# A change to a kernel

A Trainium2 kernel in Tile. Each change is traced through the code before it is run; then its result is given, and at the end why.

## The inputs

From the reference program:

~~~python
D_MODEL = 1024
BATCH = 1
SEQ = 256
DEPTH = 2
D_FF = 2816
DEEPNORM_ALPHA = (2.0 * DEPTH) ** 0.25
DEEPNORM_BETA = (8.0 * DEPTH) ** -0.25
LN_EPS = 1e-5
RMS_EPS = 1e-6
CONV_K = 4
GDN_QK_HEADS = 4
GDN_V_HEADS = 8
GDN_DK = 128
GDN_DV = 128
GDN_CHUNK = 64
GDN_QK_W = GDN_QK_HEADS * GDN_DK
GDN_V_W = GDN_V_HEADS * GDN_DV
GDN_CONV_DIM = 2 * GDN_QK_W + GDN_V_W
SSD_D_INNER = D_MODEL
SSD_HEADDIM = 64
SSD_HEADS = SSD_D_INNER // SSD_HEADDIM
SSD_GROUPS = 2
SSD_STATE = 128
SSD_CHUNK = 128
SSD_CONV_DIM = SSD_D_INNER + 2 * SSD_GROUPS * SSD_STATE
HYB_IN = GDN_CONV_DIM + GDN_V_W + 2 * GDN_V_HEADS + SSD_D_INNER + SSD_CONV_DIM + SSD_HEADS
HYB_OUT = GDN_V_W + SSD_D_INNER
NSA_HEADS = 16
NSA_GROUPS = 2
NSA_DK = 64
NSA_DV = 64
ROPE_DIM = NSA_DK // 4
ROPE_THETA = 500000.0
CMP_LEN = 32
CMP_STRIDE = 16
CMP_HIDDEN = 256
SEL_LEN = 64
SEL_TOPK = 8
SEL_LOCAL = 2
FORCE_SCORE = 1e4
WINDOW = 512
Q_BLOCK = 128
kernel_name = 'hybrid_gdn_ssd_nsa_macaron_deepnorm'
~~~

The reference program's inputs, by name, type and shape:

~~~text
x: float32 [1, 256, 1024]
positions: int32 [1, 256]
ln_g: float32 [2, 3, 1024]
ln_b: float32 [2, 3, 1024]
ffn_w_in: float32 [2, 2, 1024, 5632]
ffn_w_out: float32 [2, 2, 2816, 1024]
hyb_w_in: float32 [1, 1024, 5664]
gdn_conv_w: float32 [1, 4, 2048]
gdn_a_log: float32 [1, 8]
gdn_dt_bias: float32 [1, 8]
gdn_norm_w: float32 [1, 128]
ssd_conv_w: float32 [1, 4, 1536]
ssd_conv_b: float32 [1, 1536]
ssd_a_log: float32 [1, 16]
ssd_dt_bias: float32 [1, 16]
ssd_d: float32 [1, 16]
ssd_norm_w: float32 [1, 1024]
hyb_w_out: float32 [1, 2048, 1024]
nsa_w_in: float32 [1, 1024, 1840]
nsa_cmp_pos: float32 [1, 2, 32, 64]
nsa_cmp_w1: float32 [1, 2, 2048, 256]
nsa_cmp_w2: float32 [1, 2, 256, 64]
nsa_w_out: float32 [1, 1024, 1024]
~~~

## The kernel

This version passes the check below. Parts that the changes do not touch are left out, as marked.

~~~python
import math
from contextlib import ExitStack
import numpy as np
import concourse.bass as bass
import concourse.tile as tile
from concourse import mybir
F32 = mybir.dt.float32
F32R = mybir.dt.float32r
I32 = mybir.dt.int32
AF = mybir.ActivationFunctionType
OP = mybir.AluOpType
AX = mybir.AxisListType.X
AX2 = mybir.AxisListType.XY
PSUM = bass.MemoryType.PSUM
P = 128
T = 256
D = 1024
KD = D // P
DFF = 2816
ALPHA = (2.0 * 2) ** 0.25
LN_EPS = 1e-5
RAW, M4 = 4, 36
CAPS = {
    "raw": (RAW, "SB"), "m4": (M4, "SB"), "x": (2, "SB"),
    "cv": (3, "SB"),
    "ps": (2, bass.MemoryType.PSUM), "mp": (2, bass.MemoryType.PSUM), "acc": (4, bass.MemoryType.PSUM),
}
QUOTAS = {"M": None, "S": (8, 8), "Z": (4, 4), "L": (4, 4), "G": (4, 4), "P": (5, 5), "Q": (5, 5), "W": (12, 24)}
KEPT = ("L", "G")
SHARE = {"tensor": 1.0}
NSA_SB = (("acc",), ("acc", "ps"), ("ps",), ("ps",))
FIRST_BASE, FIRST_STEP, FIRST_X = 36, (2, 2), 1024
CATCH = 1
W_HYB, W_NSA = (60.0, 140.0, 25.0, 40.0, 15.0), (70.0, 60.0, 40.0, 20.0)
KEEP_WARM = 5500
def H3(t, h):
    return t.rearrange("p (h t) -> p h t", h=h)
DEBUG = None
TRACE = None
class Tl:
    def __init__(self, tag, shape, dtype, name, stream, quota, space):
        self.tag, self.shape, self.dtype, self.name = tag, list(shape), dtype, name
        self.stream, self.quota, self.space = stream, quota, space
        self.real = None
        self.acc = []
        self.left = 0
        self.end = 0.0
        self.order = None
        self.slot_free = None
    def view(self):
        n = 1
        for s in self.shape[1:]:
            n *= s
        return V(self, (), 0, self.shape[0], np.arange(n, dtype=np.int32).reshape(self.shape[1:]), self.dtype)
class V:
    def __init__(self, t, chain, p0, p1, ids, dtype):
        self.t, self.chain, self.p0, self.p1, self.ids, self.dtype = t, chain, p0, p1, ids, dtype
    @property
    def shape(self):
        return [self.p1 - self.p0] + list(self.ids.shape)
    def _new(self, step, ids, p0=None, p1=None, dtype=None):
        return V(self.t, self.chain + (step,), self.p0 if p0 is None else p0, self.p1 if p1 is None else p1, ids,
                 dtype or self.dtype)
    def __getitem__(self, key):
        k = key if isinstance(key, tuple) else (key,)
        a, b, st = k[0].indices(self.p1 - self.p0)
        assert st == 1
        return self._new(("get", key), self.ids[k[1:]], self.p0 + a, self.p0 + b)
    def rearrange(self, pat, **sizes):
        def toks(s):
            out, cur = [], None
            for w in s.replace("(", " ( ").replace(")", " ) ").split():
                if w == "(":
                    cur = []
                elif w == ")":
                    out.append(cur)
                    cur = None
                elif cur is None:
                    out.append([w])
                else:
                    cur.append(w)
            return out
        left, right = (toks(s) for s in pat.split("->"))
        assert left[0] == right[0] and len(left[0]) == 1
        dims = {}
        for grp, n in zip(left[1:], self.ids.shape, strict=True):
            known = 1
            free = None
            for w in grp:
                if w in sizes:
                    dims[w] = sizes[w]
                    known *= sizes[w]
                else:
                    assert free is None
                    free = w
            if free is not None:
                dims[free] = n // known
        names = [w for g in left[1:] for w in g]
        x = self.ids.reshape([dims[w] for w in names])
        x = x.transpose([names.index(w) for g in right[1:] for w in g])
        shape = []
        for g in right[1:]:
            n = 1
            for w in g:
                n *= dims[w]
            shape.append(n)
        return self._new(("re", pat, sizes), x.reshape(shape))
    def to_broadcast(self, shape):
        return self._new(("bc", list(shape)), np.broadcast_to(self.ids, shape[1:]))
    def bitcast(self, dt):
        return self._new(("bit", dt), self.ids, dtype=dt)
    def real(self):
        x = self.t.real
        for s in self.chain:
            if s[0] == "get":
                x = x[s[1]]
            elif s[0] == "re":
                x = x.rearrange(s[1], **s[2])
            elif s[0] == "bc":
                x = x.to_broadcast(s[1])
            else:
                x = x.bitcast(s[1])
        return x
class Op:
    __slots__ = ("eng", "fn", "args", "kw", "idx", "prio", "cost", "table", "deps", "succ", "ndep", "ready", "start",
                 "end", "alloc", "dense", "alts", "tiles", "nbytes", "quad", "port")
class Plan:
    SEM = 150.0
    LAT = {"tensor": dict(tensor=0.0, vector=197.0, scalar=197.0, gpsimd=224.0, sync=250.0),
           "vector": dict(tensor=202.0, vector=127.0, scalar=165.0, gpsimd=155.0, sync=120.0),
           "scalar": dict(tensor=217.0, vector=152.0, scalar=131.0, gpsimd=170.0, sync=150.0),
           "gpsimd": dict(tensor=203.0, vector=100.0, scalar=150.0, gpsimd=112.0, sync=150.0)}
    LATE = 84.0
    SWITCH = 1300.0
    def __init__(self):
        self.ops = []
        self.tiles = []
        self.base = 0
        self.gate = None
        for e in ("tensor", "vector", "scalar", "gpsimd", "sync"):
            setattr(self, e, _Eng(self, e))
    def tile(self, tag, shape, dtype, name, stream="", quota=None, space="SB"):
        t = Tl(tag, shape, dtype, name, stream, quota, space)
        self.tiles.append(t)
        return t.view()
    def add(self, eng, fn, args, kw, alts=None):
        op = Op()
        op.eng, op.fn, op.args, op.kw, op.idx = eng, fn, args, kw, len(self.ops)
# ... lines 149 to 194 left out
    def price(self, op, eng, fn, args, kw):
        def n(a):
            return a.ids.size
        ps = lambda a: isinstance(a, V) and a.t.space == bass.MemoryType.PSUM
        if eng == "tensor":
# ... lines 200 to 202 left out
            N, M = r.ids.size, l.ids.size
# ... lines 204 to 212 left out
        N = n(args[0]) if isinstance(args[0], V) else n(args[1])
        if isinstance(args[1] if len(args) > 1 else None, V):
            N = max(N, n(args[1]))
# ... lines 216 to 239 left out
    def latency(self, op, eng, to):
        late = eng == "tensor" and not op.quad and op.args[1].dtype != F32R and op.args[2].ids.size <= P
        return self.LAT[eng][to] + (self.LATE if late and to != "tensor" else 0.0)
    @staticmethod
    def quadrant(op):
        l, r = op.args[1:3]
        return l.p1 - l.p0 <= 64 or (op.fn != "transpose" and l.dtype != F32R and l.ids.size <= 64)
    @staticmethod
    def port(eng, fn, args):
        if eng == "gpsimd":
            return fn in ("tensor_tensor", "tensor_copy") and args[-1] is not OP.pow
        if eng != "vector":
            return False
        sb = [isinstance(a, V) and a.t.space == "SB" for a in args]
        if fn == "tensor_tensor":
            return sb[1] and sb[2]
        if fn == "scalar_tensor_tensor":
            return sb[1] and sb[3]
        return fn in ("tensor_copy", "tensor_scalar") and sb[0] and sb[1]
    TURN = 150.0
    TABLES = {"Exp": "exp", "Silu": "silu", "Sin": "silu"}
    def order(self, caps):
# ... lines 262 to 290 left out
        recent = []
        order = []
        left = len(ops)
        def pending_before(tag, stream, idx):
            for k, q in queues.items():
                if k[0] == tag and k[1] != stream and k[1] not in KEPT and heads[k] < len(q) and q[heads[k]].order < idx:
                    return True
            return False
        def release_ready(op):
            for e in [op.eng] + [a[0] for a in (op.alts or [])]:
                ready[e].append(op)
        def try_alloc(key):
            q = queues[key]
            while heads[key] < len(q):
                t = q[heads[key]]
                wait = blocked[key].get(id(t))
                if not wait:
                    return
                fs = free_slots[t.tag]
                if not fs:
                    return
                if t.quota is not None:
                    small, big = t.quota
                    lim = small if pending_before(t.tag, t.stream, t.order) else big
                    if live[key] >= lim:
                        return
                i = min(range(len(fs)), key=lambda j: fs[j])
                t.slot_free = fs.pop(i)
                live[key] += 1
                heads[key] += 1
                del blocked[key][id(t)]
                granted.append(t)
                for op in wait:
# ... lines 324 to 327 left out
        def try_tag(tag):
            n = -1
            while n != len(granted):
                n = len(granted)
                for k in queues:
                    if k[0] == tag:
                        try_alloc(k)
        def deps_done(op):
            for t in list(op.alloc or []):
                if t.slot_free is not None:
                    op.alloc.remove(t)
                    op.ready = max(op.ready, t.slot_free)
            if op.alloc:
                for t in op.alloc:
                    blocked[(t.tag, t.stream)].setdefault(id(t), []).append(op)
                for tag in {t.tag for t in op.alloc}:
                    try_tag(tag)
            else:
                release_ready(op)
# ... lines 347 to 430 left out
    def emit(self, tc, pools, order):
        nc = tc.nc
        count = 0
        with tc.manual_schedule():
            for eng, fn, args, kw in order:
                def res(a):
                    nonlocal count
                    if not isinstance(a, V):
                        return a
                    t = a.t
                    if t.real is None:
                        pool, bufs = pools[t.tag]
                        count += 1
                        t.real = pool.tile(t.shape, t.dtype, name=f"{t.name}_{count}", tag=t.tag)
                    return a.real()
                r = getattr(getattr(nc, eng), fn)(*[res(a) for a in args], **{k: res(a) for k, a in kw.items()})
                if DEBUG is not None:
                    DEBUG(r, eng, fn, args)
class _Eng:
    def __init__(self, plan, name):
        self._plan, self._name = plan, name
    def __getattr__(self, fn):
        return lambda *args, **kw: self._plan.add(self._name, fn, args, kw)
class _Gate:
    def __init__(self, plan, idx):
        self.plan, self.idx = plan, idx
    def __enter__(self):
        self.plan.gate = self.idx
    def __exit__(self, *a):
        self.plan.gate = None
class K:
    NT = 2
    LAG = 5
    def __init__(self, plan, ins, caps):
        self.nc = self.plan = plan
        self.i = ins
        self.caps = caps
        self.consts()
    def one(self, shape, name, dtype=F32, bufs=1):
        tag = "c_" + name
        self.caps.setdefault(tag, (bufs, "SB"))
        return self.plan.tile(tag, shape, dtype, name, stream="")
    def sm(self, shape, name, bufs=1, dtype=F32):
        n = 1
        for s in shape[1:]:
            n *= s
        if self.arena is None or self.arena[1] + n > 1024:
            self.arena = [self.m4(1024, "arena"), 0]
        t, o = self.arena
        self.arena[1] += n
        v = t[:shape[0], o:o + n]
        if dtype != F32:
            v = v.bitcast(dtype)
        if len(shape) > 2:
            names = "abcdef"[:len(shape) - 1]
            v = v.rearrange(f"p ({' '.join(names)}) -> p {' '.join(names)}", **dict(zip(names, shape[1:])))
        return v
    def m4(self, n, name, stream="M", dtype=F32):
        quota = QUOTAS[stream]
        return self.plan.tile("m4", [P, 1024], dtype, name, stream=stream, quota=quota)[:, :n]
    def pair(self, name):
        t = self.plan.tile("cv", [P, 2 * T], F32, name)
        return t[:, :T], t[:, T:]
    def bank(self, tag):
        return self.plan.tile(tag, [P, 512], F32, tag, space=bass.MemoryType.PSUM)
    def consts(self):
        nc = self.nc
        self.ones = self.one([P, P], "ones")
        nc.gpsimd.memset(self.ones, 1.0)
        def sel(name, op, cm, cj):
            m = self.one([P, P], name)
            nc.gpsimd.affine_select(m, self.ones, pattern=[[cj, P]], compare_op=op, fill=0.0, base=0,
                                    channel_multiplier=cm)
            return m
        self.zeros = self.one([P, P], "zeros")
        nc.gpsimd.memset(self.zeros, 0.0)
        self.ident = sel("ident", OP.is_equal, 1, -1)
        self.m_le = sel("m_le", OP.is_ge, -1, 1)
        self.m_lt = sel("m_lt", OP.is_gt, -1, 1)
        self.m_gt = sel("m_gt", OP.is_gt, 1, -1)
        self.m_gtr = self.one([P, P], "m_gtr", F32R)
        self.copy(self.m_gtr, self.m_gt)
        self.mhalf = self.one([P, 1], "mhalf")
        nc.vector.memset(self.mhalf, -0.5)
    def copy(self, out, in_):
        self.plan.add("scalar", "activation", (out, in_, AF.Copy), {}, alts=[("vector", "tensor_copy", (out, in_), {})])
    def zero(self, t):
        n = int(t.ids.size) // P
        if len(t.shape) == 3:
            t = t.rearrange("p a b -> p (a b)")
        self.nc.sync.dma_start(H3(t, n), self.zeros[:, None, :].to_broadcast([P, n, P]))
    def split(self, hi, lo, src):
        self.copy(hi, src)
        self.nc.vector.tensor_tensor(lo, src, hi.bitcast(F32), OP.subtract)
    def unit(self, srcs, parts):
        raw = self.plan.tile("raw", [P, 2048], F32, "raw", stream="W")
        for dst, src in srcs:
            self.nc.sync.dma_start(dst(raw), src)
        out = []
        for f in parts:
            v = f(raw)
            n = int(v.ids.size)
            shape = v.shape
            hi = self.m4(n, "whi", "W", F32R)
            lo = self.m4(n, "wlo", "W", F32R)
            if len(shape) == 3:
                hi, lo = (t.rearrange("p (a b) -> p a b", a=shape[1]) for t in (hi, lo))
            self.split(hi, lo, v)
            out.append((hi, lo))
        return out
    def unit_cols(self, w, c0, n):
        v3 = lambda r: r[:, :KD * n].rearrange("p (k n) -> p k n", k=KD)
        parts = [lambda r, e=e: v3(r)[:, :, e * P:(e + 1) * P] for e in range(n // P)]
        return self.unit([(v3, w[:, :, c0:c0 + n])], parts)
    def unit_rows(self, w, k0, nk, c0, n):
        v3 = lambda r: r[:, :nk * n].rearrange("p (k n) -> p k n", k=nk)
        g = min(nk, 1024 // n)
        out = self.unit([(v3, w[:, k0:k0 + nk, c0:c0 + n])],
                        [lambda r, e=e: v3(r)[:, e:e + g, :] for e in range(0, nk, g)])
        return [(hi[:, k, :], lo[:, k, :]) for hi, lo in out for k in range(g)]
    def tok_weights(self, w, c0, n):
        nk = 2048 // n
        out = []
        for k0 in range(0, KD, nk):
            out += self.unit_rows(w, k0, min(nk, KD), c0, n)
        return out
    def pair_weights(self, w, c0, c1, n):
        out = []
        for k0 in range(0, KD, 4):
            raw = self.plan.tile("raw", [P, 2048], F32, "raw", stream="W")
# ... lines 561 to 573 left out
    def mm3(self, out, a, b, start, stop):
        (ah, al), (bh, bl) = a, b
        mm = self.nc.tensor.matmul
        mm(out, ah, bh, start=start, stop=False)
        mm(out, ah, bl, start=False, stop=False)
        mm(out, al, bh, start=False, stop=stop)
    def new_x(self, name="x"):
        t = self.plan.tile("x", [P, KD, 2, 2, P], F32R, "x", stream="")
        return [t[:, :, 0], t[:, :, 1], t]
    def transpose_half(self, x, b, h, q, scale=None, c0=None):
        nc = self.nc
        c0 = q * 512 if c0 is None else c0
# ... lines 586 to 596 left out
    def xk(self, x, k):
        return tuple(x[e][:, k].rearrange("p b t -> p (b t)") for e in range(2))
    def xb(self, x, b, k):
        return x[0][:, k, b, :], x[1][:, k, b, :]
    def proj_two(self, x, w):
        ps = self.bank("ps")
        mm = self.nc.tensor.matmul
        for k in range(KD):
            mm(ps, w[0][:, k, :], x[2][:, k].rearrange("p h b t -> p (h b t)"), start=k == 0, stop=False)
        for k in range(KD):
            mm(ps[:, :T], w[1][:, k, :], self.xk(x, k)[0], start=False, stop=k == KD - 1)
        return ps
    def add_two(self, out, ps):
        self.nc.scalar.activation(out, ps[:, T:], AF.Copy)
        self.nc.vector.tensor_tensor(out, ps[:, :T], out, OP.add)
    def proj_steps(self, x, w, ps):
        for k in range(KD):
            self.mm3(ps, (w[0][:, k, :], w[1][:, k, :]), self.xk(x, k), k == 0, k == KD - 1)
            yield
# ... lines 616 to 636 left out
    def proj_tok(self, x, b, w, ps):
        for _ in self.proj_tok_steps(x, b, w, ps):
            pass
    def proj_tok_steps(self, x, b, w, ps):
        mm = self.nc.tensor.matmul
        for k in range(KD):
            xh, xl = self.xb(x, b, k)
            mm(ps, xh, w[k][0], start=k == 0, stop=False)
            mm(ps, xl, w[k][0], start=False, stop=False)
            yield
        for k in range(KD):
            mm(ps, self.xb(x, b, k)[0], w[k][1], start=False, stop=k == KD - 1)
            if k % 2:
                yield
    def late(self):
        return _Gate(self.plan, self.mark)
    def ln_params(self, l, j):
        g = self.m4(D, "lng", "W")
        bb = self.m4(D, "lnb", "W")
        for t, n in ((g, 'ln_g'), (bb, 'ln_b')):
            self.nc.sync.dma_start(t, self.i[n][l, j:j + 1, :].partition_broadcast(P).rearrange("p a d -> p (a d)"))
        return g, bb
    def layer_norm(self, b, acc, s, gb, x, last):
        nc, V = self.nc, self.nc.vector
# ... lines 661 to 680 left out
    def scale_h(self, b):
        for c in range(2):
            s = slice(c * 512, (c + 1) * 512)
            self.nc.scalar.activation(self.ah[b][:, s], self.ah[b][:, s], AF.Copy, scale=ALPHA)
    def out_terms(self, acc, terms, first, last, then):
        n = len(terms)
        def go(b, f, c):
            st, w = terms[f]
            cs = slice(c * 512, (c + 1) * 512)
            self.mm3(acc[b][c], st(b), (w[0][:, cs], w[1][:, cs]), first and f == 0, last and f == n - 1)
# ... lines 691 to 701 left out
    def accs(self):
        return [[self.bank("acc") for c in range(2)] for b in range(2)]
    def ffn(self, l, j, x, then):
# ... lines 705 to 707 left out
        acc = self.accs()
        NF = DFF // P
        NT = 1 if self.first else self.NT
        pairs = {}
        def gtiles(f):
            if f // 2 not in pairs:
                pairs[f // 2] = self.m4(1024, "g", "G", F32R).rearrange("p (a t) -> p a t", a=4)
            v = pairs[f // 2]
            return v[:, f % 2 * 2, :], v[:, f % 2 * 2 + 1, :]
        def out_mm(b, f, g, wo, cols=range(2)):
            for c in cols:
                cs = slice(c * 512, (c + 1) * 512)
                bs = slice(b * P, (b + 1) * P)
                self.mm3(acc[b][c], (g[0][:, bs], g[1][:, bs]), (wo[0][:, cs], wo[1][:, cs]), f == 0, f == NF - 1)
# ... lines 722 to 759 left out
        def flush(keep):
            while len(todo) > keep:
                f, g, wo = todo.pop(0)
                out_mm(0, f, g, wo)
                if f >= NF - self.LAG:
                    late.append((f, g, wo))
                else:
                    out_mm(1, f, g, wo)
# ... lines 768 to 800 left out
    def row(self, n, name, srcs):
        t = self.sm([P, n], name)
        o = 0
        for s in srcs:
            m = s.shape[-1]
            with self.late():
                self.nc.sync.dma_start(t[:, o:o + m], s.partition_broadcast(P).rearrange("p a d -> p (a d)"))
            o += m
        return t
    def level_masks(self):
        nc = self.nc
        lm = self.sm([P, 2, 32], "lm")
        for lev in (4, 5):
            n = 1 << lev
            nb = 32 // n
            for c in range(2):
                v = lm[c * 64:(c + 1) * 64, lev - 4, :].rearrange("p (j i) -> p j i", i=n)
                o = self.ones[c * 64:(c + 1) * 64, :32].rearrange("p (j i) -> p j i", i=n)
                nc.gpsimd.affine_select(v, o, pattern=[[-2 * n, nb], [0, n]], compare_op=OP.is_ge, fill=0.0,
                                        base=-n, channel_multiplier=1)
                nc.gpsimd.affine_select(v, v, pattern=[[2 * n, nb], [0, n]], compare_op=OP.is_ge, fill=0.0,
                                        base=2 * n - 1, channel_multiplier=-1)
        hm = self.sm([P, 2], "hm")
        nc.vector.tensor_reduce(hm, self.ident.rearrange("p (q a c) -> p a q c", a=2, c=16), AX2, OP.add)
        return lm, hm
    def conv_tile(self, ps, cw, off, n, c, bias, dst):
        nc = self.nc
        w = lambda k: cw[:, off + k * n + c:off + k * n + c + 1]
        cv, src = self.pair("cv")
        nc.scalar.activation(src, ps, AF.Copy)
        if bias is None:
            nc.scalar.activation(cv, src, AF.Copy, scale=w(3))
        else:
            nc.scalar.activation(cv, src, AF.Identity, scale=w(3), bias=bias)
        for d in (1, 2, 3):
            nc.vector.scalar_tensor_tensor(cv[:, d:], src[:, :T - d], w(3 - d), cv[:, d:], OP.mult, OP.add)
        nc.scalar.activation(dst, cv, AF.Silu)
    def sigmoid(self, dst, src):
        V = self.nc.vector
        V.tensor_scalar(dst, src, -1.0, 87.0, OP.mult, OP.min)
        self.nc.scalar.activation(dst, dst, AF.Exp)
        V.tensor_scalar(dst, dst, 1.0, None, OP.add)
        V.reciprocal(dst, dst)
    def decays(self, g, dst, stream, bank):
        nc = self.nc
        for q in range(2):
            bm = self.m4(1024, "bm", stream, F32R).rearrange("p (e h t) -> p e h t", e=2, h=4)
            for e in range(2):
                nc.gpsimd.affine_select(bm[:, e], g[e][:, q * 4:q * 4 + 4, None].to_broadcast([P, 4, P]),
                                        pattern=[[0, 4], [1, P]], compare_op=OP.is_ge, fill=0.0, base=0,
                                        channel_multiplier=-1)
            ps = self.bank(bank)
            for e in range(2):
                nc.tensor.matmul(ps, self.m_gtr, bm[:, e].rearrange("p h t -> p (h t)"), start=e == 0, stop=e == 1)
            nc.scalar.activation(dst[:, q * 4:q * 4 + 4, :], H3(ps, 4), AF.Exp)
    def z_gate(self, x, w_in, c0, zs):
        ws = [self.tok_weights(w_in, c0 + c * 512, 512) for c in range(2)]
        for b in range(2):
            for c in range(2):
                ps = self.bank("ps")
                self.proj_tok(x, b, ws[c], ps)
                self.nc.scalar.activation(zs[b][:, c * 512:(c + 1) * 512], ps, AF.Silu)
    def z_gate_steps(self, x, w_in, c0, zs, gated):
        for c in range(2):
            w = self.tok_weights(w_in, c0 + c * 512, 512)
            for b in range(2):
                ps = self.bank("ps")
                for k in range(KD):
                    self.mm3(ps, self.xb(x, b, k), w[k], k == 0, k == KD - 1)
                    yield
                z = zs[b][:, c * 512:(c + 1) * 512]
                self.nc.scalar.activation(z, ps, AF.Copy)
                self.nc.scalar.activation(z, z, AF.Silu)
            gated.append(c)
    def hybrid(self, x, then):
        self.arena = None
        nc, i = self.nc, self.i
        V = nc.vector
# ... lines 879 to 881 left out
        two = lambda t: t.rearrange("p (h r) -> p h r", r=2)
# ... lines 883 to 906 left out
        ps = self.bank("ps")[:32, :T]
# ... lines 908 to 914 left out
        sm = self.sm([P, 2, 32], "smg")
        self.copy(sm, H3(pt[:, :64], 2))
        nc.scalar.activation(rate, rate, AF.Exp)
        beta = self.sm([P, 2, 8], "beta")
        self.sigmoid(beta, sm[:, :, 0:8])
# ... lines 920 to 924 left out
        V.scalar_tensor_tensor(t1, xs, -1.0, xs, OP.mult, OP.max)
        nc.scalar.activation(t1, t1, AF.Exp, scale=-1.0)
        V.tensor_scalar(t2, t1, 2.0, None, OP.add)
        V.reciprocal(t2, t2)
        V.tensor_tensor(t1, t1, t2, OP.mult)
        V.tensor_tensor(t2, t1, t1, OP.mult)
        V.tensor_scalar(sp, t2, 2.0 / 19, 2.0 / 17, OP.mult, OP.add)
        for n in (15, 13, 11, 9, 7, 5, 3, 1):
            V.tensor_tensor(sp, sp, t2, OP.mult)
            V.tensor_scalar(sp, sp, 2.0 / n, None, OP.add)
        V.tensor_tensor(sp, sp, t1, OP.mult)
        V.scalar_tensor_tensor(sp, xs, 0.0, sp, OP.max, OP.add)
        g = self.sm([P, 2, 24], "g24")
        V.scalar_tensor_tensor(g, sp, -1.0, rate[:, None, :].to_broadcast([P, 2, 24]), OP.mult, OP.mult)
        gh, gl = (self.sm([P, 2, 24], n, dtype=F32R) for n in ("gh", "gl"))
        V.tensor_copy(gh, g)
        V.tensor_tensor(gl, g, gh.bitcast(F32), OP.subtract)
        g2 = [gh, gl]
        pg = self.bank("mp")
        gf = g.rearrange("p b h -> p (b h)")
        for n, m in enumerate((self.m_le, self.m_gt, self.ones)):
            nc.tensor.matmul(pg[:, n * 48:(n + 1) * 48], m, gf, start=True, stop=True)
        E = self.sm([P, 3, 2, 24], "E")
        nc.scalar.activation(E.rearrange("p a b h -> p (a b h)"), pg[:, :144], AF.Exp)
        eg, ek = E[:, 0], E[:, 1]
        kT = H3(self.m4(1024, "kT"), 4)
        qT = H3(self.m4(1024, "qT"), 4)
        def gdn_conv(dests, banks=("ps", "ps")):
            for n in range(0, len(dests), 2):
                w = self.unit_cols(w_in, dests[n][0] * P, 256)
                for e in range(2):
                    c, dst = dests[n + e]
                    ps = self.bank(banks[e])[:, :T]
                    yield from self.proj_steps(x, w[e], ps)
                    self.conv_tile(ps, cw, 0, 16, c, None, dst)
        for _ in gdn_conv([(4 + n, kT[:, n, :]) for n in range(4)] + [(n, qT[:, n, :]) for n in range(4)], ("ps", "acc")):
            pass
        pn = self.bank("mp")[:64, :T]
        for n, src in enumerate((kT, qT)):
            sq = H3(self.m4(1024, "sq"), 4)
            nc.scalar.activation(sq, src, AF.Square)
            for h in range(4):
                o, c = n * 4 + h, h % 2
                nc.tensor.matmul(pn[c * 32:(c + 1) * 32], one_of[:, 31 - o:63 - o], sq[:, h, :],
                                 start=n == 0 and h < 2, stop=n == 1 and h > 1, tile_position=(0, c * 32))
        snT = self.sm([64, T], "snT")
        self.copy(snT, pn)
        pn = self.bank("mp")
        for b in range(2):
            nc.tensor.transpose(pn[:, b * 64:(b + 1) * 64], snT[:, b * P:(b + 1) * P], self.ident[:64, :64])
# ... lines 975 to 977 left out
        for c in range(2):
            V.tensor_scalar(ss.rearrange("p b n (h two) -> p two b (n h)", two=2)[:, c],
                            H3(pn[:, :128], 2)[:, :, c * 33:c * 33 + 8].rearrange("p b (o two) -> p two b o", two=2)[:, 0],
                            1e-6, None, OP.add)
        nc.gpsimd.tensor_tensor(fl(rn), fl(ss), self.mhalf.to_broadcast([P, 16]), OP.pow)
# ... lines 983 to 987 left out
        V.tensor_scalar(rq, rn[:, :, 1, :], 128.0 ** -0.5, None, OP.mult)
        bp = self.sm([P, 2, 8], "bp")
        for b in range(2):
            V.tensor_tensor(two(bp[:, b, :]), two(beta[:, b, :]), rk2[:, b, :, None].to_broadcast([P, 4, 2]), OP.mult)
        bcT = xT = snw = None
        oT, blk, vts = [None, None], [], [None, None]
        over, turned, gated = [], [], []
        def delta():
            for b in range(2):
                tb = slice(b * P, (b + 1) * P)
                DT = H3(self.m4(1024, f"DT{b}"), 8)
                self.decays([t[:, b, 0:8] for t in g2], DT, "M", "acc")
                pk, pq = self.bank("acc"), self.bank("acc")
                for h in range(4):
                    nc.tensor.matmul(pk[:, h * P:(h + 1) * P], kT[:, h, tb], kT[:, h, tb], start=True, stop=True)
                    nc.tensor.matmul(pq[:, h * P:(h + 1) * P], kT[:, h, tb], qT[:, h, tb], start=True, stop=True)
                kq = self.m4(1024, "kq")
                km, qm = H3(kq[:, :512], 4), H3(kq[:, 512:], 4)
                V.tensor_tensor(km, H3(pk, 4), self.m_lt[:, None, :].to_broadcast([P, 4, P]), OP.mult)
                V.tensor_tensor(qm, H3(pq, 4), self.m_le[:, None, :].to_broadcast([P, 4, P]), OP.mult)
                AT = H3(self.m4(1024, f"AT{b}"), 8)
                yield
                for h in range(8):
                    V.scalar_tensor_tensor(AT[:, h, :], DT[:, h, :], bp[:, b, h:h + 1], km[:, h // 2, :], OP.mult, OP.mult)
                d4 = DT.rearrange("p (h r) t -> p h r t", r=2)
                V.tensor_tensor(d4, d4, qm[:, :, None, :].to_broadcast([P, 4, 2, P]), OP.mult)
                blk.append(dict(attnT=DT, AT=AT))
            QS = [slice(32 * Q, 32 * Q + 32) for Q in range(4)]
            sw = [self.m4(1024, f"sw{n}") for n in range(2)]
            z5 = lambda t: t.rearrange("p (r a b h) -> p r a b h", r=16, a=2, b=2)
            a4 = lambda t: t.rearrange("p (r a c) -> p r a c", r=16, a=2)
            Z, Zt = sw[0][:, :512], sw[0][:, 512:]
            Ab, W, tmp = (sw[1][:, o:o + 256].rearrange("p (r c) -> p r c", c=16) for o in (512, 768, 0))
            self.zero(W)
            nc.gpsimd.affine_select(W, W, pattern=[[1, 16], [-1, 16]], compare_op=OP.not_equal, fill=1.0, base=0,
                                    channel_multiplier=0)
            for b in range(2):
                yield
                for Q in range(4):
                    self.copy(z5(Z)[QS[Q], :, :, b, :].rearrange("p r a h -> p h a r"),
                              blk[b]['AT'][QS[Q], :, QS[Q]].rearrange("p h (a r) -> p h a r", a=2))
            V.transpose(Zt, Z)
            V.tensor_scalar(Ab, a4(Zt)[:, :, 0, :], hm[:, 0:1], None, OP.mult)
            V.scalar_tensor_tensor(Ab, a4(Zt)[:, :, 1, :], hm[:, 1:2], Ab, OP.mult, OP.add)
            for j in range(15):
                u = tmp[:, j + 1:, :j + 1]
                V.tensor_tensor(u, Ab[:, j + 1:, j, None].to_broadcast([P, 15 - j, j + 1]),
                                W[:, j, None, :j + 1].to_broadcast([P, 15 - j, j + 1]), OP.mult)
                V.tensor_tensor(W[:, j + 1:, :j + 1], W[:, j + 1:, :j + 1], u, OP.subtract)
                yield
            for e in range(2):
                V.tensor_scalar(a4(Z)[:, :, e, :], W, hm[:, e:e + 1], None, OP.mult)
            V.transpose(Zt, Z)
            for b, d in enumerate(blk):
                Y = H3(self.m4(1024, f"Y{b}"), 8)
                self.zero(Y)
                XT = self.m4(1024, f"XT{b}")
# ... lines 1045 to 1058 left out
            CP = [slice(0, 64), slice(64, 128)]
# ... lines 1060 to 1111 left out
            S = None
            neg = self.sm([P, 8], "neg")
            V.tensor_scalar(neg, eg[:, 1, 0:8], -1.0, None, OP.mult)
            for b, d in enumerate(blk):
# ... lines 1116 to 1138 left out
                if b == 0:
                    S = H3(self.m4(1024, "S"), 8)
# ... lines 1141 to 1148 left out
            for b, d in enumerate(blk):
# ... lines 1150 to 1187 left out
                turned.append(b)
        def space():
            nonlocal bcT, xT, snw
            vT = [H3(self.m4(1024, f"vT{n}"), 4) for n in range(2)]
# ... lines 1192 to 1220 left out
        def gate():
            yield from self.z_gate_steps(x, w_in, 3088, zs, gated)
        def space2():
# ... lines 1224 to 1226 left out
            for q in range(2):
                while len(over) <= q:
                    yield 'wait'
                cols = slice(q * 512, (q + 1) * 512)
                hs = slice(8 + q * 8, 16 + q * 8)
                xds, ys = (self.m4(1024, f"{n}{q}", "S").rearrange("p (b c) -> p b c", b=2) for n in ("xdt", "y"))
                S0 = None
                for b in range(2):
                    tb = slice(b * P, (b + 1) * P)
                    xdt, y = xds[:, b], ys[:, b]
                    yield
                    pt = self.bank("mp")
                    for c in range(4):
                        nc.tensor.transpose(pt[:, c * P:(c + 1) * P], xT[q][:, c, tb], self.ident)
                    V.tensor_tensor(hv(xdt), hv(pt), sp[:, b, hs, None].to_broadcast([P, 8, 64]), OP.mult)
                    V.tensor_tensor(hv(y), hv(pt), dsk[:, q * 8:q * 8 + 8, None].to_broadcast([P, 8, 64]), OP.mult)
                    pc = self.bank("mp")
                    nc.tensor.matmul(pc[:, :P], bcT[:, q, tb], bcT[:, 2 + q, tb], start=True, stop=True)
                    cb = self.sm([P, P], "cb", bufs=2)
                    V.tensor_tensor(cb, pc[:, :P], self.m_le, OP.mult)
                    G = H3(self.m4(1024, "G", "S"), 8)
                    yield
                    self.decays([t[:, b, 8 + q * 8:16 + q * 8] for t in g2], G, "S", "mp")
                    V.tensor_tensor(G, G, cb[:, None, :].to_broadcast([P, 8, P]), OP.mult)
                    yield
                    ps = self.bank("mp")
                    for h in range(8):
                        nc.tensor.matmul(ps[:, h * 64:(h + 1) * 64], G[:, h, :], xdt[:, h * 64:h * 64 + 64], start=True, stop=True)
                    V.tensor_tensor(y, y, ps, OP.add)
                    if b == 1:
                        yield
                        po = self.bank("mp")
                        nc.tensor.matmul(po, bcT[:, 2 + q, tb], S0, start=True, stop=True)
                        t = self.m4(512, "yo", "S")
                        V.tensor_tensor(hv(t), hv(po), eg[:, 1, hs, None].to_broadcast([P, 8, 64]), OP.mult)
                        V.tensor_tensor(y, y, t, OP.add)
                    else:
                        V.tensor_tensor(hv(xdt), hv(xdt), ek[:, 0, hs, None].to_broadcast([P, 8, 64]), OP.mult)
                        S0 = self.m4(512, "S0", "S")
                        yield
                        pt = self.bank("mp")
                        nc.tensor.transpose(pt[:, :P], bcT[:, q, tb], self.ident)
                        bt = self.sm([P, P], "bt")
                        self.copy(bt, pt[:, :P])
                        yield
                        ps = self.bank("mp")
                        nc.tensor.matmul(ps, bt, xdt, start=True, stop=True)
                        self.copy(S0, ps)
                    while len(gated) <= q:
                        yield 'wait'
# ... lines 1277 to 1288 left out
        acc = []
# ... lines 1290 to 1308 left out
    def rope_tables(self):
        nc, V = self.nc, self.nc.vector
# ... lines 1311 to 1328 left out
        M = 1.5 * 2.0 ** 23
        self.cs = []
# ... lines 1331 to 1346 left out
    def tt(self, out, a, b, op):
        self.plan.add("gpsimd", "tensor_tensor", (out, a, b, op), {}, alts=[("vector", "tensor_tensor", (out, a, b, op), {})])
    def rope(self, x, b, heads):
        c, s = (t[:, b, None, :].to_broadcast([P, heads, 8]) for t in self.cs)
        x1, x2 = x[:, :, 0:8], x[:, :, 8:16]
        tmp = self.sm([P, 4, 8, 8], "rtmp", bufs=2)
        a, d, e, f = (tmp[:, n, :heads, :] for n in range(4))
        self.tt(a, x1, c, OP.mult)
        self.tt(d, x2, s, OP.mult)
        self.tt(e, x2, c, OP.mult)
        self.tt(f, x1, s, OP.mult)
        self.tt(x1, a, d, OP.subtract)
        self.tt(x2, e, f, OP.add)
    def nsa(self, x, then):
        self.arena = None
        nc, i = self.nc, self.i
        V = nc.vector
        w_in = i['nsa_w_in'][0].rearrange("(k p) n -> p k n", p=P)
        BIG = 2.0 ** 100
# ... lines 1366 to 1378 left out
        def chunk(r):
            out = []
            for k0, nk in ((0, 6), (6, 2)):
                v3 = lambda t, nk=nk: t[:, :nk * 280].rearrange("p (k n) -> p k n", k=nk)
                ks = slice(k0, k0 + nk)
                parts = self.unit([(lambda t, v3=v3: v3(t)[:, :, 0:256], w_in[:, ks, 1280 + r * 256:1536 + r * 256]),
                                   (lambda t, v3=v3: v3(t)[:, :, 256:280], w_in[:, ks, 1792 + r * 24:1816 + r * 24])],
                                  [lambda t, v3=v3, e=e: v3(t)[:, e:min(e + 3, nk), :] for e in range(0, nk, 3)])
                out += [(hi[:, k, :], lo[:, k, :]) for hi, lo in parts for k in range(hi.shape[1])]
            return out
# ... lines 1389 to 1392 left out
        def kv(b):
            for r in range(2):
                ps = self.bank("ps")
                yield from self.proj_tok_steps(x, b, ws[r], ps[:, :280])
                nc.scalar.activation(ktok[:, b, r, :, 0, :], H3(ps[:, :128], 2), AF.Copy)
                self.copy(vtok[:, b, r, :], ps[:, 128:256])
                self.copy(gat[:, b, r * 24:(r + 1) * 24], ps[:, 256:280])
        mz = H3(self.m4(512, "mz"), 4)
        nc.gpsimd.memset(mz, 0.0)
        nc.gpsimd.affine_select(mz, mz, pattern=[[0, 4], [-1, P]], compare_op=OP.is_ge, fill=-BIG, base=0,
                                channel_multiplier=1)
# ... lines 1404 to 1412 left out
        def blk(name, w):
            m = self.sm([P, P // w], name)
            nc.gpsimd.affine_select(m, self.ones[:, :P // w], pattern=[[-w, P // w]], compare_op=OP.is_ge, fill=0.0,
                                    base=0, channel_multiplier=1)
            nc.gpsimd.affine_select(m, m, pattern=[[w, P // w]], compare_op=OP.is_ge, fill=0.0,
                                    base=w - 1, channel_multiplier=-1)
            return m
# ... lines 1420 to 1451 left out
        def keys(b):
            self.rope(ktok[:, b, :, :, 0, :].rearrange("p r g d -> p (r g) d"), b, 4)
            nc.gpsimd.tensor_copy(ktok[:, b, :, :, 1, :], ktok[:, b, :, :, 0, :])
            pt = self.bank("mp")
            for r in range(2):
                for g in range(2):
                    o = (g * 2 + r) * P
                    nc.tensor.transpose(pt[:, o:o + P], ktok[:, b, r, g].rearrange("p c d -> p (c d)"), self.ident)
            tb = slice(b * P, (b + 1) * P)
            self.split(kd[0][:, :, :, tb], kd[1][:, :, :, tb], pt.rearrange("p (g r t) -> p g r t", g=2, r=2))
        wq = self.tok_weights(w_in, 0, 512)
        done = set()
        def wait(*what):
            while not done.issuperset(what):
                yield 'wait'
        def dense():
            for b in range(2):
                yield from kv(b)
                if b == 1:
                    yield from compress_in()
                yield from queries(0, wq, [b])
                keys(b)
                self.sigmoid(gat[:, b], gat[:, b])
                done.add(("k", b))
                self.scale_h(b)
                yield
            yield from queries(1, self.tok_weights(w_in, 512, 512), range(2))
        kcb = self.sm([P, 2, 2, 16], "kcb")
        vbd = self.m4(1024, "vbd").rearrange("p (g n d) -> p g n d", g=2, n=8)
        F = self.m4(1024, "F").rearrange("p (v g t) -> p v g t", v=2, g=2)
        X = self.m4(1024, "X").rearrange("p (v k g c) -> p v k g c", v=2, k=16, g=2)
# ... lines 1483 to 1566 left out
        HALF = [slice(0, 64), slice(64, 128)]
        SB, turn = NSA_SB, [0]
        def attend(g, b):
            N = (b + 1) * P
            per = 2 - b
            gv = gat[:, b, :].rearrange("p (h two r) -> p two r h", two=2, r=3)
            PT = {}
# ... lines 1574 to 1595 left out
                        tiles.append(self.m4(1024, "P", "P").rearrange("p (h r t) -> p h r t", r=2, t=N))
# ... lines 1597 to 1642 left out
        def attention():
            for g in range(2):
                for b in range(2):
                    yield from wait(("k", b), ("q", g, b))
                    yield from attend(g, b)
                    done.add(("o", g, b))
        def compressed():
            yield from compress()
            for b in range(2):
                yield from wait(("q", 0, b), ("q", 1, b))
                yield from cmp_probs(b)
        w_out = i['nsa_w_out'][0].rearrange("(k p) n -> p k n", p=P)
        acc = []
        def term(t):
            parts = self.unit_rows(w_out, 2 * t, 2, 0, D)
            return [((lambda b, k=2 * t + e: self.xb(oT, b, k)), parts[e]) for e in range(2)]
# ... lines 1659 to 1674 left out
    def run(self, stages):
# ... lines 1676 to 1680 left out
        def spin(*heads):
            for n in heads:
                nc.tensor.matmul(warm[:, :n * P], self.ones, self.ones[:, None, :].to_broadcast([P, n, P]),
                                 start=True, stop=True)
        spin(4, 2)
        for b in range(2):
# ... lines 1687 to 1695 left out
            self.ah[b] = h
        self.plan.base = 0
        for n, (kind, l, j, idx) in enumerate(stages):
            last = n == len(stages) - 1
            state = {}
            def then(b, acc, s, state=state, last=last, l=l, idx=idx):
                if b == 0:
                    state['x'] = None if last else self.new_x()
                    state['gb'] = self.ln_params(l, idx)
                self.layer_norm(b, acc, s, state['gb'], state['x'], last)
            if kind == 'ffn':
                self.ffn(l, j, x, lambda b, acc: then(b, acc, 0.5))
            elif kind == 'hyb':
                self.hybrid(x, lambda b, acc: then(b, acc, 1.0))
            else:
                self.nsa(x, lambda b, acc: then(b, acc, 1.0))
            x = state['x']
STAGES = [('ffn', 0, 0, 0), ('hyb', 0, 0, 1), ('ffn', 0, 1, 2), ('ffn', 1, 0, 0), ('nsa', 1, 0, 1), ('ffn', 1, 1, 2)]
def program(tc, ctx, ins, stages):
    caps = dict(CAPS)
    plan = Plan()
    K(plan, ins, caps).run(stages)
    order = plan.order({k: n for k, (n, _) in caps.items()})
    pools = {}
    for tag, (n, space) in caps.items():
        kw = dict(space=PSUM) if space == bass.MemoryType.PSUM else {}
        pools[tag] = (ctx.enter_context(tc.tile_pool(name="t_" + tag, bufs=n, **kw)), n)
    plan.emit(tc, pools, order)
    return plan
_INS = ['x', 'positions', 'ln_g', 'ln_b', 'ffn_w_in', 'ffn_w_out', 'hyb_w_in', 'gdn_conv_w', 'gdn_a_log',
        'gdn_dt_bias', 'gdn_norm_w', 'ssd_conv_w', 'ssd_conv_b', 'ssd_a_log', 'ssd_dt_bias', 'ssd_d',
        'ssd_norm_w', 'hyb_w_out', 'nsa_w_in', 'nsa_cmp_pos', 'nsa_cmp_w1', 'nsa_cmp_w2', 'nsa_w_out']
def kernel(**inputs):
    import concourse.bacc as bacc
    from concourse.bass_utils import run_bass_kernel_spmd
    nc = bacc.Bacc("TRN2", target_bir_lowering=False, num_devices=1, dynamic_dma_scratch_size=4096)
    arrays, ins = {}, {}
    for name in _INS:
        a = np.ascontiguousarray(inputs[name])
        if a.dtype.kind in "iu":
            a = a.astype(np.int64)
        arrays[f"in_{name}_dram"] = a
        ins[name] = nc.dram_tensor(f"in_{name}_dram", a.shape, mybir.dt.from_np(a.dtype), kind="ExternalInput").ap()
    ins['out'] = nc.dram_tensor("out_0_dram", (1, T, D), F32, kind="ExternalOutput").ap()
    with tile.TileContext(nc) as tc, ExitStack() as ctx:
        program(tc, ctx, ins, STAGES)
    r = run_bass_kernel_spmd(nc, [arrays], core_ids=[0])
    return r.results[0]["out_0_dram"]
~~~

## The check

Each version is built for the chip and then run in the instruction-level simulator with its race detector on. The run must end, and the outputs must be finite and agree with the reference within bounds. A version can fail by a data race, a semaphore race, a deadlock, NaN or inf, wrong values, a read of memory that it has not written, or a refusal by the build. The simulator fills memory that was never written with NaN and refuses most reads of bytes that still belong to an earlier tile. Tile gives a tile its slot at its first write; tiles of one tag take their slots in the order in which the code first writes them, while other ready work may be reordered; a deadlock over slots is found when the kernel is built.

## Change 1, to the kernel above

~~~diff
--- before.py
+++ after.py
@@ -23,6 +23,7 @@
 CAPS = {
     "raw": (RAW, "SB"), "m4": (M4, "SB"), "x": (2, "SB"),
     "cv": (3, "SB"),
+    "dr": (1, bass.MemoryType.DRAM),
     "ps": (2, bass.MemoryType.PSUM), "mp": (2, bass.MemoryType.PSUM), "acc": (4, bass.MemoryType.PSUM),
 }
 QUOTAS = {"M": None, "S": (8, 8), "Z": (4, 4), "L": (4, 4), "G": (4, 4), "P": (5, 5), "Q": (5, 5), "W": (12, 24)}
@@ -107,6 +108,10 @@
         return self._new(("re", pat, sizes), x.reshape(shape))
     def to_broadcast(self, shape):
         return self._new(("bc", list(shape)), np.broadcast_to(self.ids, shape[1:]))
+    def spread(self, n):
+        v = self._new(("all", n), self.ids)
+        v.n = n
+        return v
     def bitcast(self, dt):
         return self._new(("bit", dt), self.ids, dtype=dt)
     def real(self):
@@ -118,6 +123,8 @@
                 x = x.rearrange(s[1], **s[2])
             elif s[0] == "bc":
                 x = x.to_broadcast(s[1])
+            elif s[0] == "all":
+                x = x.partition_broadcast(s[1]).rearrange("p a b -> p (a b)")
             else:
                 x = x.bitcast(s[1])
         return x
@@ -311,7 +318,7 @@
                     return
                 if t.quota is not None:
                     small, big = t.quota
-                    lim = small if pending_before(t.tag, t.stream, t.order) else big
+                    lim = small if len(fs) <= 8 and pending_before(t.tag, t.stream, t.order) else big
                     if live[key] >= lim:
                         return
                 i = min(range(len(fs)), key=lambda j: fs[j])
@@ -508,8 +515,6 @@
         self.m_le = sel("m_le", OP.is_ge, -1, 1)
         self.m_lt = sel("m_lt", OP.is_gt, -1, 1)
         self.m_gt = sel("m_gt", OP.is_gt, 1, -1)
-        self.m_gtr = self.one([P, P], "m_gtr", F32R)
-        self.copy(self.m_gtr, self.m_gt)
         self.mhalf = self.one([P, 1], "mhalf")
         nc.vector.memset(self.mhalf, -0.5)
     def copy(self, out, in_):
@@ -841,18 +846,14 @@
         self.nc.scalar.activation(dst, dst, AF.Exp)
         V.tensor_scalar(dst, dst, 1.0, None, OP.add)
         V.reciprocal(dst, dst)
-    def decays(self, g, dst, stream, bank):
+    def decays(self, cum, r0, cs, dst):
         nc = self.nc
+        nc.sync.dma_start(dst.rearrange("p h t -> p (h t)"), cum[r0:r0 + 8, :].spread(P))
         for q in range(2):
-            bm = self.m4(1024, "bm", stream, F32R).rearrange("p (e h t) -> p e h t", e=2, h=4)
-            for e in range(2):
-                nc.gpsimd.affine_select(bm[:, e], g[e][:, q * 4:q * 4 + 4, None].to_broadcast([P, 4, P]),
-                                        pattern=[[0, 4], [1, P]], compare_op=OP.is_ge, fill=0.0, base=0,
-                                        channel_multiplier=-1)
-            ps = self.bank(bank)
-            for e in range(2):
-                nc.tensor.matmul(ps, self.m_gtr, bm[:, e].rearrange("p h t -> p (h t)"), start=e == 0, stop=e == 1)
-            nc.scalar.activation(dst[:, q * 4:q * 4 + 4, :], H3(ps, 4), AF.Exp)
+            for h in range(q * 4, q * 4 + 4):
+                nc.scalar.activation(dst[:, h, :], dst[:, h, :], AF.Relu, scale=-1.0, bias=cs[:, h:h + 1])
+            d = dst[:, q * 4:q * 4 + 4, :]
+            nc.scalar.activation(d, d, AF.Exp, scale=-1.0)
     def z_gate(self, x, w_in, c0, zs):
         ws = [self.tok_weights(w_in, c0 + c * 512, 512) for c in range(2)]
         for b in range(2):
@@ -936,17 +937,20 @@
         V.scalar_tensor_tensor(sp, xs, 0.0, sp, OP.max, OP.add)
         g = self.sm([P, 2, 24], "g24")
         V.scalar_tensor_tensor(g, sp, -1.0, rate[:, None, :].to_broadcast([P, 2, 24]), OP.mult, OP.mult)
-        gh, gl = (self.sm([P, 2, 24], n, dtype=F32R) for n in ("gh", "gl"))
-        V.tensor_copy(gh, g)
-        V.tensor_tensor(gl, g, gh.bitcast(F32), OP.subtract)
-        g2 = [gh, gl]
         pg = self.bank("mp")
         gf = g.rearrange("p b h -> p (b h)")
         for n, m in enumerate((self.m_le, self.m_gt, self.ones)):
             nc.tensor.matmul(pg[:, n * 48:(n + 1) * 48], m, gf, start=True, stop=True)
+        nc.tensor.matmul(pg[:48, 384:512], gf, self.m_le, start=True, stop=True)
         E = self.sm([P, 3, 2, 24], "E")
         nc.scalar.activation(E.rearrange("p a b h -> p (a b h)"), pg[:, :144], AF.Exp)
         eg, ek = E[:, 0], E[:, 1]
+        cs = self.sm([P, 2, 24], "cs")
+        V.tensor_copy(cs.rearrange("p b h -> p (b h)"), pg[:, :48])
+        cT = self.sm([48, P], "cT")
+        V.tensor_copy(cT, pg[:48, 384:512])
+        cum = self.plan.tile("dr", [48, P], F32, "cum", space=bass.MemoryType.DRAM)
+        nc.sync.dma_start(cum, cT)
         kT = H3(self.m4(1024, "kT"), 4)
         qT = H3(self.m4(1024, "qT"), 4)
         def gdn_conv(dests, banks=("ps", "ps")):
@@ -996,7 +1000,7 @@
             for b in range(2):
                 tb = slice(b * P, (b + 1) * P)
                 DT = H3(self.m4(1024, f"DT{b}"), 8)
-                self.decays([t[:, b, 0:8] for t in g2], DT, "M", "acc")
+                self.decays(cum, b * 24, cs[:, b, 0:8], DT)
                 pk, pq = self.bank("acc"), self.bank("acc")
                 for h in range(4):
                     nc.tensor.matmul(pk[:, h * P:(h + 1) * P], kT[:, h, tb], kT[:, h, tb], start=True, stop=True)
@@ -1246,7 +1250,7 @@
                     V.tensor_tensor(cb, pc[:, :P], self.m_le, OP.mult)
                     G = H3(self.m4(1024, "G", "S"), 8)
                     yield
-                    self.decays([t[:, b, 8 + q * 8:16 + q * 8] for t in g2], G, "S", "mp")
+                    self.decays(cum, b * 24 + 8 + q * 8, cs[:, b, hs], G)
                     V.tensor_tensor(G, G, cb[:, None, :].to_broadcast([P, 8, P]), OP.mult)
                     yield
                     ps = self.bank("mp")
@@ -1718,7 +1722,7 @@
     order = plan.order({k: n for k, (n, _) in caps.items()})
     pools = {}
     for tag, (n, space) in caps.items():
-        kw = dict(space=PSUM) if space == bass.MemoryType.PSUM else {}
+        kw = dict(space=dict(PSUM=PSUM, DRAM=bass.MemoryType.DRAM)[space]) if space != "SB" else {}
         pools[tag] = (ctx.enter_context(tc.tile_pool(name="t_" + tag, bufs=n, **kw)), n)
     plan.emit(tc, pools, order)
     return plan
~~~

### Trace

1. The hunks in the diff's order.
- `CAPS`: new tag `"dr"`, one buffer, DRAM.
- `V.spread`: appends the step `("all", n)`, keeps `ids`, `p0` and `p1`, and sets `v.n`.
- `V.real`: replays `"all"` as `partition_broadcast(...)` plus a rearrange.
- `try_alloc`: `lim` is `small` only when `len(fs) <= 8` and something earlier is pending.
- `consts`: `m_gtr` and its copy go.
- `decays`: one DMA into `dst`, eight Relu and two Exp activations replace the two `bm` tiles, four matmuls and two PSUM banks.
- `hybrid`: `gh`, `gl` and `g2` go. A fourth matmul into `pg[:48, 384:512]`, tiles `cs`, `cT` and `cum`, and a store to DRAM are added.
- `delta` and `space2`: new arguments to `decays`.
- `program`: `kw` is looked up by space.

2. Pool creation: does `dict(PSUM=PSUM, DRAM=bass.MemoryType.DRAM)[space]` resolve? The keys are the strings "PSUM" and "DRAM", and `space` is `bass.MemoryType.PSUM` or `.DRAM`. The lookup works if those members are strings or compare and hash as strings. The printed lines do not show their type, so a small risk of a build error stays. For `"SB"` the condition `space != "SB"` is false and `kw` is `{}`. A DRAM pool is an ordinary kind of pool for this builder.

3. Old mathematics. `m_gt` is 1 where p > j, and `bm[p,h,t]` is g[p,h] where t >= p. The product at (i,t) is the sum of g over i < p <= t. For t <= i it is 0, and Exp gives 1.

4. New mathematics. `m_le` is 1 where p <= j, so `pg[:, :48]`, computed with `m_le` as stationary operand, is the inclusive cumulative sum at token i, columns ordered (b h). The fourth matmul has stationary `gf` [128,48] and moving `m_le` [128,128]. Its output [48,128] at (bh,t) is the sum over p <= t of g[p,bh], the same sum transposed.

`decays` computes Relu(-cum[t] + cs[p]), then Exp with scale -1. `g` is `sp * -1 * rate`, with `rate` an exponential and `sp` a softplus, so g <= 0 and cum falls with t. For t > p the Relu argument is cs[p] - cum[t] >= 0, and the result is exp(cum[t] - cs[p]), the sum of g over p < u <= t. For t <= p Relu gives 0 and Exp gives 1. The two forms agree, the unmasked half included. Exp only sees arguments <= 0, so it cannot overflow.

5. Is rounding a danger? The new form subtracts two fp32 sums. If a sum reached about 1000, the spacing is about 6e-5, which is a relative error of that order in the decay. The operands `gf` and `m_le` are plain F32, as in the existing three matmuls. The bound of the check is not printed, but an error of this size is small.

6. Indices. `gf` flattens "b h" with 24 per b. `delta` uses `b * 24`: rows 0..7, then 24..31, matching `cs[:, b, 0:8]`. `space2` uses `b * 24 + 8 + q * 8`: (q=0,b=0) gives 8..15, (0,1) gives 32..39, (1,1) gives 40..47, matching `hs = slice(8 + q * 8, 16 + q * 8)`. The last row is 47 of 48. Inside `decays`, `cs[:, h:h + 1]` runs h = 0..7 over a [128,8] view, a legal [P,1] bias.

7. Order of the broadcast. `cum[r0:r0 + 8, :]` is [8,128]; `partition_broadcast(P)` gives [P,8,128] and the rearrange gives [P,1024], index h*128+t. `dst.rearrange("p h t -> p (h t)")` has the same order and size. `ln_params` uses the same call chain on a DRAM source. Zero partition step lies on the DRAM source only.

8. Does the new matmul disturb `pg`? The bank holds 512 fp32 columns; columns 0..143 and 384..511 are disjoint. Each matmul has `start=True` and none accumulates. The Trainium skill's PSUM page states that `first_mm` clears status bits over the bank and quadrants, not data, so the earlier 144 columns keep their values. Rows 0..47 are written and exactly `pg[:48, 384:512]` is read; rows 48..63 are not read there.

9. Bank collision: ScalarE reads `pg[:, :144]` for `E`, and VectorE reads the bank twice for `cs` and `cT`. The PSUM page warns that two engines reading one bank collide. Emission goes through Tile, which serializes two engines on one bank of a tensor. That closes the pair.

10. Who writes each byte first? `cT` [48,128] is written whole by `tensor_copy`, then `nc.sync.dma_start(cum, cT)` writes all 48*128 elements, and only then do the generators read `cum`. The Trainium skill's DMA page says that a DMA reading what an earlier DMA wrote is not ordered by sharing a queue and needs the first one's completion semaphore. Is that wait present? `cum` is a pool tile, so the store and each load are recorded accesses of one tile, and Tile emits the wait. In the planner `spread` keeps `p0`, `p1` and `ids`, so the load covers rows r0..r0+7 and overlaps the store.

11. `DT` and `G` now get their slot at the DMA instead of at an Exp. `dst` is written in full, 1024 columns, before any Relu; each Relu and each Exp works in place on the same range, and Tile orders same-tile accesses. DMA writes SBUF, so the operand is legal. Relu with a pointer bias is a legal ScalarE operation, and the ScalarE page lists relu in the exp set.

12. Space and names. `sm` loses 96 columns (`gh`, `gl`) and gains 48+128, net 80; at worst one more arena tile. Each `decays` call drops two `bm` tiles. `m_gtr` is gone, saving 512 bytes per partition; its only printed reader was the old `decays`. `cs` and `cum` are closed over by `delta` and `space2`; whether a left-out line of `hybrid` rebinds them cannot be seen. `add` and `price` are partly left out; `v.n` has no printed reader.

13. Can the quota change deadlock? Only `W` has `small` different from `big` (12, 24), so only W behaves differently. Formerly W passed 12 only when no earlier tile of another stream outside `KEPT` was pending. Now it also passes 12 while at least 9 slots are free. A grant made with 9 free leaves 8 of 36. Could M then need more than the remainder while the W holders wait on M? `delta` takes `DT0`, `DT1`, `AT0`, `AT1`, `kq`, `sw0`, `sw1`, `Y0`, `Y1`, `XT0`, `XT1` and more, and output weights can fill W early. Against that, conv and gate weights are consumed without `delta` and free slots, and `kq`, `sq` and the removed `bm` lower M's need. The left-out parts of `order` and `weave` decide; no line shows a stuck state. The risk stays open.

14. Correction to step 11's slot remark: `DT` gets its slot by the planner through `op.alloc` of the sync operation, handled by the generic `deps_done`, so the engine change alters no order between M tiles.

15. Weighing. The algebra, indices, bank use and first writes all close. The riskiest new access is the DRAM round trip, closed by `cum` being one pool tile written whole by `nc.sync.dma_start(cum, cT)` before any load is traced. What remains is a planner deadlock from the looser W limit and a builder error in the pool lookup, both possible and neither shown. The forecast is a pass.

Verdict before the run: it passes the check (chance of passing: 73 in 100).

### Result

The version passed the check. It also gave the right result on a Trainium2 chip.

## Why change 1 passed

A near version produced NaN or inf:

~~~text
NonfiniteError: dt.float32@DT1_388_2490_set+640:[[1024, 128], [1, 128]]_acted has 319 nonfinite elements, 1.947021484375%
~~~

From that version to this one:

~~~diff
--- before.py
+++ after.py
@@ -319,5 +319,5 @@
                 if t.quota is not None:
                     small, big = t.quota
-                    lim = small if pending_before(t.tag, t.stream, t.order) else big
+                    lim = small if len(fs) <= 8 and pending_before(t.tag, t.stream, t.order) else big
                     if live[key] >= lim:
                         return
@@ -850,6 +850,9 @@
         nc = self.nc
         nc.sync.dma_start(dst.rearrange("p h t -> p (h t)"), cum[r0:r0 + 8, :].spread(P))
-        for h in range(8):
-            nc.scalar.activation(dst[:, h, :], dst[:, h, :], AF.Exp, bias=cs[:, h:h + 1])
+        for q in range(2):
+            for h in range(q * 4, q * 4 + 4):
+                nc.scalar.activation(dst[:, h, :], dst[:, h, :], AF.Relu, scale=-1.0, bias=cs[:, h:h + 1])
+            d = dst[:, q * 4:q * 4 + 4, :]
+            nc.scalar.activation(d, d, AF.Exp, scale=-1.0)
     def z_gate(self, x, w_in, c0, zs):
         ws = [self.tok_weights(w_in, c0 + c * 512, 512) for c in range(2)]
@@ -944,5 +947,5 @@
         eg, ek = E[:, 0], E[:, 1]
         cs = self.sm([P, 2, 24], "cs")
-        V.tensor_scalar(cs.rearrange("p b h -> p (b h)"), pg[:, :48], -1.0, None, OP.mult)
+        V.tensor_copy(cs.rearrange("p b h -> p (b h)"), pg[:, :48])
         cT = self.sm([48, P], "cT")
         V.tensor_copy(cT, pg[:48, 384:512])
@@ -1009,10 +1012,8 @@
                 AT = H3(self.m4(1024, f"AT{b}"), 8)
                 yield
-                V.tensor_tensor(AT.rearrange("p (h r) t -> p h r t", r=2), km[:, :, None, :].to_broadcast([P, 4, 2, P]),
-                                two(bp[:, b, :])[:, :, :, None].to_broadcast([P, 4, 2, P]), OP.mult)
-                V.scalar_tensor_tensor(AT, DT, 1.0, AT, OP.min, OP.mult)
+                for h in range(8):
+                    V.scalar_tensor_tensor(AT[:, h, :], DT[:, h, :], bp[:, b, h:h + 1], km[:, h // 2, :], OP.mult, OP.mult)
                 d4 = DT.rearrange("p (h r) t -> p h r t", r=2)
-                for r in range(2):
-                    V.scalar_tensor_tensor(d4[:, :, r, :], d4[:, :, r, :], 1.0, qm, OP.min, OP.mult)
+                V.tensor_tensor(d4, d4, qm[:, :, None, :].to_broadcast([P, 4, 2, P]), OP.mult)
                 blk.append(dict(attnT=DT, AT=AT))
             QS = [slice(32 * Q, 32 * Q + 32) for Q in range(4)]
@@ -1251,5 +1252,5 @@
                     yield
                     self.decays(cum, b * 24 + 8 + q * 8, cs[:, b, hs], G)
-                    V.scalar_tensor_tensor(G, G, 1.0, cb[:, None, :].to_broadcast([P, 8, P]), OP.min, OP.mult)
+                    V.tensor_tensor(G, G, cb[:, None, :].to_broadcast([P, 8, P]), OP.mult)
                     yield
                     ps = self.bank("mp")
~~~

The easiest place to break was the half that is masked only later, t < p. There `cum[t] - cs[p]` is a sum of non-negative decays and can exceed what `Exp` can hold in fp32. `AF.Relu, scale=-1.0, bias=cs[:, h:h + 1]` turns it into max(0, cs[p] - cum[t]), which is 0 there. `nc.scalar.activation(d, d, AF.Exp, scale=-1.0)` then sees only arguments at or below 0 and gives 1, as the old matmul form did.

The near version stored `-1.0` times the sums in `cs` and took `AF.Exp` directly, relying on a later `OP.min` with 1.0. The message names `DT1`, offset 640: in element steps, 640/128 is head 5 of `dst`. It counts 319 of 128*128 = 16384 elements, 1.947%, nonfinite in that write. That is an overflow on the way. The min would have clipped infinity to 1, but it comes after the check on the written value. The rule comes from the message: a nonfinite activation result fails even if a later line would remove it. Whether the near version would give right values on a chip is not run.

The trace in hindsight. The forecast was right. Step 4 decided it: with Relu in front, "Exp only sees arguments <= 0", the line the near version lacked. Step 15 instead named the DRAM round trip as riskiest; it holds too.

Step 13 is false in part: "`kq`, `sq` and the removed `bm` lower M's need". Both `kq` and `sq` are still allocated with `self.m4(1024, ...)`; only the removed `bm` tiles, two per `decays` call in `delta`, lower it.

The result settles the open pool lookup of step 2, the rounding of step 5 and the quota deadlock of step 13 for this build. Step 12 on rebinding of `cs` and `cum`, and step 13, rested on left-out lines.

To carry over. When a masked decay matrix is rebuilt as `Exp` of a difference of cumulative sums, check the sign of the argument in the half that is masked later: a clip or mask after `Exp` does not stop the nonfinite value being written.
